# A change to a kernel

A Trainium2 kernel in raw Bass. Each change is traced through the code before it is run; then its result is given, and at the end why.

## The inputs

From the reference program:

~~~python
D_MODEL = 1024
BATCH = 1
SEQ = 256
DEPTH = 2
N_HEADS = 16
HEAD_DIM = D_MODEL // N_HEADS
D_FF = ((8 * D_MODEL // 3 + 127) // 128) * 128
CONV_WIDTH = 3
CHUNK = 64
Q_BLOCK = 128
N_A_LAYERS = DEPTH // 2
N_B_LAYERS = DEPTH - N_A_LAYERS
RMS_EPS = 1e-6
FORGET_BIAS = 3.0
N_MIXERS = 2
N_ATTN_LAYERS = (DEPTH + 1) // 2
N_REC_LAYERS = DEPTH // 2
HEAD_DIM_2 = 64
N_HEADS_2 = D_MODEL // HEAD_DIM_2
N_KV_HEADS = 2
GROUP = N_HEADS_2 // N_KV_HEADS
ATTN_WIDTH = N_HEADS_2 * HEAD_DIM_2
KV_WIDTH = N_KV_HEADS * HEAD_DIM_2
ATTN_IN = 2 * ATTN_WIDTH + 2 * KV_WIDTH
WINDOW = 128
ATTN_BLOCK = 128
ROPE_THETA = 500000.0
ROPE_DIM = HEAD_DIM_2 // 4
REC_HEADS = 8
REC_KEY_DIM = 128
REC_VALUE_DIM = D_MODEL // REC_HEADS
FORGET_DIM = REC_HEADS * REC_KEY_DIM
REC_WIDTH = REC_HEADS * REC_VALUE_DIM
REC_IN = 2 * FORGET_DIM + 2 * REC_WIDTH
REC_CHUNK = 32
NORM_EPS = 1e-6
_drawn_inputs = setup_inputs
def setup_inputs(seed=0):
    out = dict(first_inputs(seed))
    for name, value in second_inputs(seed + 1).items():
        if name != "x":
            out[name + "_2"] = value
    return out
def setup_inputs(seed=0):
    import zlib
    import numpy as np
    out = dict(_drawn_inputs(seed))
    spreads = {}
    factors = {'pre_norm_w_2': 3.141,
     'post_norm_w_2': 4.831,
     'attn_sinks_2': 5.254,
     'rec_lb_logits_2': 2.802,
     'rec_gnorm_w_2': 27.207,
     'attn_b_out_2': 8.0}
    for name, (base, spread) in spreads.items():
        noise = np.random.default_rng([zlib.crc32(name.encode()), seed]).standard_normal(out[name].shape)
        drawn = base * np.exp(spread * noise) if base else spread * noise
        out[name] = __import__('jax').numpy.asarray(drawn.astype(out[name].dtype))
    for name, factor in factors.items():
        out[name] = (out[name] * factor).astype(out[name].dtype)
    return out
~~~

## The kernel

This version passes the check below. Parts that the changes do not touch are left out, as marked.

~~~python
from contextlib import ExitStack
import numpy as np
import concourse.bass as bass
from concourse import mybir
F32 = mybir.dt.float32
F32R = mybir.dt.float32r
BF16 = mybir.dt.bfloat16
I32 = mybir.dt.int32
I8 = mybir.dt.int8
ALU = mybir.AluOpType
ACT = mybir.ActivationFunctionType
AX = mybir.AxisListType
P = 128
D = 1024
T = 256
TT = T // P
KT = D // P
# ... lines 18 to 20 left out
FF = 2816
NJ = FF // 256
# ... lines 23 to 27 left out
ROPE_HALF = 8
# ... lines 29 to 61 left out
def build(nc, stream, pvec, post_g, x_in, wf, bf, b_in, b_out, sinks, gnorm, pos, out):
    with ExitStack() as ctx:
# ... lines 64 to 71 left out
        xT_hi, xT_lo = xT[:, :, 0, :], xT[:, :, 1, :]
        oT_hi = sb("oT_hi", [P, KT, T], F32R)
# ... lines 74 to 81 left out
        arena = sb("arena", [P, 11264])
        ident = sb("ident", [P, P])
# ... lines 84 to 100 left out
        ang = sb("ang", [P, 4, TT, ROPE_HALF])
        cosin = sb("cosin", [P, 2, TT, ROPE_HALF])
# ... lines 103 to 112 left out
        psC = ctx.enter_context(nc.psum_tensor("psC", [P, 4, 512], F32))
        psD = ctx.enter_context(nc.psum_tensor("psD", [P, 4, 512], F32))
# ... lines 115 to 120 left out
        half_lo = sem("half_lo")
        first_x = sem("first_x")
        first_rows = sem("first_rows")
        last_rows_new = sem("last_rows_new")
        hi_done = sem("hi_done")
        lo_done = sem("lo_done")
        unit_done = sem("unit_done")
# ... lines 128 to 157 left out
        kv_lo_done = sem("kv_lo_done")
        rows_done = sem("rows_done")
        xT_turned = sem("xT_turned")
        xT_hi_done = sem("xT_hi_done")
        xT_lo_done = sem("xT_lo_done")
        h_new = sem("h_new")
# ... lines 164 to 167 left out
        rope = {n: sem(f"rope_{n}") for n in ("arg", "sin", "applied", "turned", "copied")}
        gate = {n: sem(f"gate_{n}") for n in ("z", "tanh", "made")}
        ffn = [{n: sem(f"ffn{i}_{n}") for n in ("upper", "lower", "added", "scaled", "centre", "tap1", "gate", "up", "gelu", "g", "g_hi", "g_lo")} for i in range(2)]
        rec = {n: sem(f"rec_{n}") for n in ("bound", "bounds", "sigmoid", "silu", "cleared", "ready", "decayed", "total", "level", "cross", "crossed",
# ... lines 172 to 226 left out
        def col(name, i=0, n=1):
            return pv[:, PV[name] + i:PV[name] + i + n]
# ... lines 229 to 236 left out
        def squares(n, tt, c):
            steps_ = post_steps(n // 2) if n % 2 else post_steps(1)
            return 2 * TT * n + steps_.index((tt, c)) + 1
# ... lines 240 to 247 left out
            return psD[:, 2 * tt + c, :]
        def xpart(n, b):
# ... lines 250 to 255 stand in the diff
            return ap.rearrange("p (b t) -> p b t", t=P)
        def diagonal(ap):
# ... lines 258 to 265 left out
        def _(sp):
            def quarter(q):
                cols = slice(512 * q, 512 * q + 512)
                sp.dma_start(raw[:, 0, cols], stream[0, :, cols]).then_inc(quarter_loaded[q], 16)
# ... lines 270 to 276 left out
            def load(u, slot):
                sp.wait_ge(lo_done, u - RAW + 1)
# ... lines 279 to 285 left out
            for tt in range(TT):
                for c in range(2):
# ... lines 288 to 290 left out
                    sp.wait_ge(h_new, 2 * TT * 5 + 2 * tt + c + 1)
                    cols = slice(768 if (tt, c) == (1, 1) else 512 * c, 512 * c + 512)
                    sp.dma_start(out[0, tt * P:tt * P + P, cols], h[:, tt, cols]).then_inc(stored, 16)
            sp.wait_ge(stored, 16 * (2 * TT + 1))
        @block.gpsimd
        def _(pool):
            nc.gpsimd.memset(ident[:, :], 0.0).then_inc(pool_step, 1)
# ... lines 298 to 346 left out
            for dst, src in ((wf_sb[:, :, 0:H], wf), (wf_sb[:, :, 32:F2], wf), (bf_sb[0:H, :], bf), (bf_sb[32:F2, :], bf),
                             (sink_bc[:, :], sinks.partition_broadcast(P)), (gn_bc[:, :], gnorm.partition_broadcast(P))):
                pool.dma_start(dst, src).then_inc(small_loaded, 16)
            pool.dma_start(gbc[:, :], post_g[0].partition_broadcast(P)).then_inc(gbc_loaded, 16)
            pool.dma_start(pv[:, PV["conv"]:NPV], pvec[:, PV["conv"]:NPV]).then_inc(conv_loaded, 16)
            def next_gain(i):
                pool.wait_ge(h_new, 2 * TT * i)
# ... lines 354 to 383 left out
        def _(act):
# ... lines 385 to 389 left out
            nsplit = [0]
            def split_hi(u, slot, raw_slot, loads, peeled):
# ... lines 392 to 394 left out
                nc.scalar.activation(w_hi[:, slot, :], raw[:, raw_slot, :], ACT.Copy).then_inc(hi_done, 1)
            def split_to(n):
                for u in range(nsplit[0], min(n, NU)):
                    split_hi(u, u % HL, u % RAW, whole_loads(u), True)
                nsplit[0] = max(nsplit[0], min(n, NU))
            def split_quarter(u, q):
                cols = slice(512 * q, 512 * q + 512)
# ... lines 402 to 409 left out
            def split_half(u, i):
                cols = slice(1024 * i, 1024 * i + 1024)
                if i == 0:
                    assert u == nsplit[0]
                    act.wait_ge(raw_loaded[u % RAW], 16 * whole_loads(u))
                    act.wait_ge(unit_done, u - HL + 1)
                nc.scalar.activation(w_hi[:, u % HL, cols], raw[:, u % RAW, cols], ACT.Copy).then_inc(hi_done if i else half_hi, 1)
                if i:
                    nsplit[0] = u + 1
            def early_quarter(u, q):
                cols = slice(512 * q, 512 * q + 512)
                if u < EARLY:
                    act.wait_ge(quarter_loaded[4 * u + q], 16)
                elif q == 0:
                    act.wait_ge(raw_loaded[u % RAW], 16 * whole_loads(u))
                nc.scalar.activation(w_hi[:, u, cols], raw[:, u, cols], ACT.Copy).then_inc(hi_done if q == 3 else quarter_hi, 1)
                nsplit[0] = u + 1
            def mean_square(n, tt, c, src, junk):
                nc.scalar.activation(junk, src, ACT.Square, scale=D ** -0.5,
# ... lines 429 to 431 left out
            def pre(n, gain):
# ... lines 433 to 442 stand in the diff
                    ins.then_inc(xT_hi_done, 1)
                    if n == 0:
                        early_quarter(0, b)
                    if n in SECOND and b in (1, 2):
                        split_half(SECOND[n], b - 1)
            def pre_square(n, tt, c):
                if n == 0:
                    act.wait_ge(x_loaded[tt], 16)
                else:
                    act.wait_ge(h_new, 2 * TT * (n - 1) + 2 * tt + c + 1)
                nc.scalar.activation(junk(tt, c), h[:, tt, 512 * c:512 * c + 512], ACT.Square, scale=D ** -0.5,
                                     accum_out=st[:, 2 * n, c, tt:tt + 1]).then_inc(norm_ss, 1)
            def pre_squares(n, tt):
# ... lines 456 to 464 stand in the diff
                    act.wait_ge(*rows_wait(i, tt, c))
# ... lines 466 to 468 left out
            def evac(name, c, dst, n):
                chunk_wait(name, c)
                act.wait_ge(row_scale, TT * n + 2)
                nc.scalar.activation(dst, bank(E0[name] + c, 1), ACT.Copy, scale=st[:, 2 * n, 4, 1:2]).then_inc(chunk_freed_s, 1)
            def conv_ffn(layer):
# ... lines 474 to 481 stand in the diff
                        act.wait_ge(f["scaled"], 2 * j + g + 1)
                        for a in range(2):
                            at = PV["conv"] + layer * 176 + (2 * j + a) * 8 + g * 4
                            ins = nc.scalar.activation(cv[:, par, g, a, :], xs[:, g, a, :], ACT.Identity,
                                                       scale=pv[:, bass.ds(at + 2, 1)], bias=pv[:, bass.ds(at + 3, 1)])
                        ins.then_inc(f["centre"], 1)
                def lower(j, up_done):
                    for g in range(2):
# ... lines 490 to 494 left out
                        nc.scalar.activation(x_low[:, g], psC[:, at:at + 2, T:2 * T], ACT.Copy).then_inc(f["lower"], 1)
# ... lines 496 to 499 left out
                def gate_hi(j, par, peeled):
# ... lines 501 to 503 left out
                    nc.scalar.activation(gT_hi[:, par].rearrange("p a t -> p (a t)"), gf, ACT.Copy).then_inc(f["g_hi"], 1)
                def chunk(j):
# ... lines 506 to 515 left out
                    if j < NJ - 1:
                        split_to(u0 + 3 * j + 5)
# ... lines 518 to 523 stand in the diff
                        def split(k):
                            first = u0 + 3 * (3 + par) + k
# ... lines 526 to 533 left out
                nsplit[0] = u0 + 3 * (NJ - 2) + 2
                for j in (NJ - 2, NJ - 1):
                    chunk(j)
            def stick():
# ... lines 538 to 552 left out
                def out_hi(p):
                    act.wait_ge(s["out"], p + 1)
                    nc.scalar.activation(oT_hi[:, p, :], psD[:, 2 * (p % 2), 0:T], ACT.Copy).then_inc(s["ohi"], 1)
                def values_evac(g):
# ... lines 557 to 559 left out
                    for tt in range(TT):
                        ins = nc.scalar.activation(vt[:, tt, 256 * g:256 * g + 256], bank(e, 0)[:, 256 * tt:256 * tt + 256], ACT.Copy,
                                                   scale=st[:, 0, 4, tt:tt + 1])
# ... lines 563 to 590 left out
            def probs_turned(w, p):
# ... lines 592 to 595 left out
                nc.scalar.activation(pair_pT[w][p % 2], psD[:, 2 * (p % 2):2 * (p % 2) + 2, 0:384], ACT.Copy).then_inc(s["pT"], 1)
            def fox():
                s = sm[0]
                u0 = U0["fox_kv"]
                def out_hi(p):
                    act.wait_ge(s["out"], p + 1)
                    nc.scalar.activation(oT_hi[:, p, :], psD[:, 2 * (p % 2), 0:T], ACT.Copy).then_inc(s["ohi"], 1)
                def values_evac(g):
# ... lines 604 to 606 left out
                    for tt in range(TT):
                        ins = nc.scalar.activation(vt[:, tt, 256 * g:256 * g + 256], bank(e, 0)[:, 256 * tt:256 * tt + 256], ACT.Copy,
                                                   scale=st[:, 4, 4, tt:tt + 1])
# ... lines 610 to 621 left out
            def window():
                s = sm[1]
                u0 = U0["at_z"]
                def gate_tanh(i):
# ... lines 626 to 628 left out
                    for a in range(2):
                        nc.scalar.activation(gate_th[:, a, :], zT[:, 2 * i + a, :], ACT.Tanh, bias=half_bz[:, 2 * i + a:2 * i + a + 1],
                                             scale=0.5)
# ... lines 632 to 635 left out
                def out_hi(p):
                    act.wait_ge(s["gated"], p + 1)
                    nc.scalar.activation(oT_hi[:, p, :], gated_t[:, p % 2, :], ACT.Copy).then_inc(s["ohi"], 1)
# ... lines 639 to 669 left out
            nc.scalar.activation(neg_tri_r[:, :], neg_tri[:, :], ACT.Copy).then_inc(consts_act, 1)
            act.wait_ge(ones_made, 1)
            nc.scalar.activation(neg_ones_r[:, :], neg_ones[:, :], ACT.Copy).then_inc(consts_act, 1)
# ... lines 673 to 694 left out
            nc.scalar.activation(wf_hi, wf_sb, ACT.Copy).then_inc(consts_act, 1)
            act.wait_ge(consts_pool, N_CONSTS)
            nc.scalar.activation(sel_r, sel, ACT.Copy).then_inc(forget["sel"], 1)
# ... lines 698 to 719 left out
            nc.scalar.activation(bout, bout_row, ACT.Copy, scale=-1.0).then_inc(bias_split, 1)
# ... lines 721 to 730 left out
            nc.scalar.activation(lbv[:, 2, :], lbv[:, 0, :], ACT.Sigmoid, scale=-1.0).then_inc(rec["bounds"], 1)
            def sigmoids(c):
# ... lines 733 to 735 left out
                nc.scalar.activation(kk[:, half], LV[:, half], ACT.Sigmoid, scale=-1.0).then_inc(rec["sigmoid"], 1)
# ... lines 737 to 759 left out
            nc.scalar.activation(sc_cross, cross_banks.rearrange("p b n -> p (b n)"), ACT.Copy).then_inc(rec["crossed"], 1)
# ... lines 761 to 765 left out
            def out_hi(b):
                for tt in range(TT):
                    act.wait_ge(rec["turned"], 2 * b + tt + 1)
                    nc.scalar.activation(oT_hi[:, 4 * b:4 * b + 4, tt * P:tt * P + P], blocks4(turned_bank(tt, b)),
                                         ACT.Copy).then_inc(rec["ohi"], 1)
# ... lines 771 to 784 left out
        def _(dve):
# ... lines 786 to 793 left out
            nsplit = [0]
            def split_lo(u, slot, raw_slot):
                dve.wait_ge(hi_done, u + 1)
                V.tensor_tensor(w_lo[:, slot, :], raw[:, raw_slot, :], w_hi[:, slot, :].bitcast(F32),
                                ALU.subtract).then_inc(lo_done, 1)
            def split_to(n):
                for u in range(nsplit[0], min(n, NU)):
                    split_lo(u, u % HL, u % RAW)
                nsplit[0] = max(nsplit[0], min(n, NU))
            def split_quarter(u, q):
                cols = slice(512 * q, 512 * q + 512)
                if q == 0:
                    assert u == nsplit[0]
                    dve.wait_ge(hi_done, u + 1)
                ins = V.tensor_tensor(w_lo[:, u % HL, cols], raw[:, u % RAW, cols], w_hi[:, u % HL, cols].bitcast(F32), ALU.subtract)
                if q == 3:
                    ins.then_inc(lo_done, 1)
# ... lines 811 to 820 stand in the diff
                if i:
                    nsplit[0] = u + 1
            def early_quarter(u, q):
                cols = slice(512 * q, 512 * q + 512)
# ... lines 825 to 828 left out
                V.tensor_tensor(w_lo[:, u, cols], raw[:, u, cols], w_hi[:, u, cols].bitcast(F32),
                                ALU.subtract).then_inc(lo_done if q == 3 else quarter_lo, 1)
                nsplit[0] = u + 1
            def half_mean(n, tt):
                at = slice(tt, tt + 1)
                dve.wait_ge(norm_ss, squares(n, tt, 0))
                V.tensor_scalar(st[:, n, 2, at], st[:, n, 0, at], EPS, None, ALU.add).then_inc(norm_half, 1)
            def row_mean(n, tt):
                at = slice(tt, tt + 1)
# ... lines 838 to 840 left out
            def pre(n, gain):
                for b in range(4):
                    if n in SECOND and b == 2:
                        pre_means(n)
# ... lines 845 to 851 stand in the diff
                        early_quarter(0, b)
                    if n in SECOND and b in (1, 2):
                        split_half(SECOND[n], b - 1)
            def pre_means(n):
                stats = st[:, 2 * n]
                dve.wait_ge(norm_ss, squares(2 * n, 1, 1))
                V.scalar_tensor_tensor(stats[:, 3, :], stats[:, 0, :], EPS, stats[:, 1, :], ALU.add, ALU.add).then_inc(pre_mean, 1)
            def pre_diagonals(n):
# ... lines 860 to 862 left out
                for tt in range(TT):
                    V.tensor_scalar(scale_diag[:, tt * P:tt * P + P], ident[:, :], st[:, 2 * n, 4, tt:tt + 1], None,
# ... lines 865 to 868 left out
            def post(i):
                n = 2 * i + 1
                dve.wait_ge(gbc_loaded, 16 * (i + 1))
                def gain(tt, c):
                    cols = slice(512 * c, 512 * c + 512)
                    dve.wait_ge(norm_ss, squares(n, tt, c))
                    V.tensor_tensor(hn[:, tt, cols], o_bank(i, tt, c), gbc[:, cols], ALU.mult).then_inc(norm_gain, 1)
                def update(tt, c):
                    cols = slice(512 * c, 512 * c + 512)
                    dve.wait_ge(norm_gain, 2 * TT * i + 2 * tt + c + 1)
                    dve.wait_ge(norm_scale, TT * i + tt + 1)
                    V.scalar_tensor_tensor(h[:, tt, cols], hn[:, tt, cols], st[:, n, 4, tt:tt + 1], h[:, tt, cols], ALU.mult,
                                           ALU.add).then_inc(h_new, 1)
# ... lines 882 to 884 left out
                gain(0, 1)
                update(0, 0)
                update(0, 1)
                if i != 4:
                    gain(1, 0)
                half_mean(n, 1)
                row_mean(n, 1)
                if i == 4:
                    gain(1, 0)
                gain(1, 1)
# ... lines 895 to 902 stand in the diff
                else:
                    update(1, 0)
                    dve.wait_ge(norm_gain, 2 * TT * i + 4)
                    for lo, hi, signal in ((512, 768, last_rows_new), (768, 1024, h_new)):
                        V.scalar_tensor_tensor(h[:, 1, lo:hi], hn[:, 1, lo:hi], st[:, n, 4, 1:2], h[:, 1, lo:hi], ALU.mult,
                                               ALU.add).then_inc(signal, 1)
# ... lines 909 to 916 left out
            def evac_features(name, c, dst, scale=None, signal=None, first=0):
                chunk_wait(name, c)
                for b in range(2):
                    k = 4 * (c - first) + 2 * b
                    src, out_ = along(bank(E0[name] + c, b)), dst[:, k:k + 2, :]
# ... lines 922 to 925 left out
                    if signal is not None and b == 0:
                        ins.then_inc(signal, 1)
                ins.then_inc(chunk_freed_v, 1)
                if signal is not None:
                    dve.wait_ge(chunk_freed_v, V_FREED[E0[name] + c])
                    V.memset(st[:, 0, 3, :], 0.0).then_inc(signal, 1)
# ... lines 932 to 1001 left out
            def stick():
# ... lines 1003 to 1020 left out
                    V.tensor_tensor(st_klo[p], part, st_khi[p].bitcast(F32), ALU.subtract).then_inc(s["split"], 1)
                def out_lo(p):
# ... lines 1023 to 1028 stand in the diff
                    split_to(u0 + 3 * g + 5)
                    keep(2 * g)
# ... lines 1031 to 1053 left out
            def normalize(w, p):
                s = sm[w]
                pair = slice(2 * p, 2 * p + 2)
# ... lines 1057 to 1062 left out
                    ins = V.tensor_tensor(part, part, bc(rsum[:, w, pair, q], b - a), ALU.mult)
                ins.then_inc(s["norm"], 1)
# ... lines 1065 to 1071 stand in the diff
                dve.wait_ge(unit_done, U0["fox_kv"] + 2 * g + 1)
                V.tensor_tensor(kT[:, 2 * g:2 * g + 2, :], along(bank(E0["fox_kv"] + 2 * g, 0)), row_bc, ALU.mult).then_inc(chunk_freed_v, 1)
            def fox():
                s = sm[0]
                u0 = U0["fox_kv"]
                def out_lo(p):
                    dve.wait_ge(s["ohi"], p + 1)
                    V.tensor_tensor(oT_lo[:, p, :], psD[:, 2 * (p % 2), 0:T], oT_hi[:, p, :].bitcast(F32), ALU.subtract).then_inc(s["olo"], 1)
# ... lines 1080 to 1101 left out
            def keys_and_values():
                e = E0["at_kv"]
                dve.wait_ge(unit_done, U0["at_kv"] + 1)
                for tt in range(TT):
                    kv, r = bank(e, tt), st[:, 8, 4, tt:tt + 1]
# ... lines 1107 to 1111 left out
                dve.wait_ge(rope["sin"], 1)
# ... lines 1113 to 1115 left out
                V.tensor_copy(kdup[:, :, :, 1, :], keys).then_inc(rope["applied"], 1)
# ... lines 1117 to 1122 left out
            def rotate_queries(c):
                dve.wait_ge(chunk_freed_v, V_FREED[E0["at_q"] + c])
                rope_rows(8 * c, 8, 4 + 16 * c).then_inc(rope["applied"], 1)
            def copy_turned(c):
                dve.wait_ge(rope["turned"], c + 1)
                for b in range(2):
                    src = psD[:, b, :] if c == 0 else psC[:, 2 * b + 1, :]
# ... lines 1130 to 1133 left out
                ins.then_inc(rope["copied"], 1)
            def window():
# ... lines 1136 to 1151 left out
                def out_lo(p):
                    dve.wait_ge(s["ohi"], p + 1)
                    V.tensor_tensor(oT_lo[:, p, :], gated_t[:, p % 2, :], oT_hi[:, p, :].bitcast(F32), ALU.subtract).then_inc(s["olo"], 1)
# ... lines 1155 to 1205 left out
            def rope_angles():
# ... lines 1207 to 1214 left out
                settle(V.tensor_scalar(ang[:, 1, :, :], ang[:, 1, :, :], MAGIC, None, ALU.subtract))
# ... lines 1216 to 1219 left out
                for piece in (c1, c2, c3):
                    settle(V.scalar_tensor_tensor(ang[:, 0, :, :], ang[:, 1, :, :], -piece, ang[:, 0, :, :], ALU.mult, ALU.add))
                settle(V.tensor_scalar(ang[:, 2, :, :], ang[:, 0, :, :], 3.1415925, -3.1415925, ALU.min, ALU.max))
                settle(magnitude(ang[:, 1, :, :], ang[:, 2, :, :]))
                V.tensor_scalar(ang[:, 3, :, :], ang[:, 1, :, :], -1.0, float(np.float32(np.pi / 2)), ALU.mult,
                                ALU.add).then_inc(rope["arg"], 1)
            V.memset(ones_row[:, :], 1.0)
# ... lines 1227 to 1237 stand in the diff
            split_to(U0["ffn0"] + 1)
            post(0)
# ... lines 1240 to 1315 left out
            V.tensor_tensor(lbv[:, 0, :], col("lb1", 0, 8), col("lb0", 0, 8), ALU.subtract).then_inc(rec["bound"], 1)
            def head(ap, k):
                return ap[:, T * k:T * k + T]
            def gates(c):
# ... lines 1320 to 1324 left out
                ins.then_inc(rec["ready"], 1)
            q_all = qT[:, :, :].rearrange("p k t -> p (k t)")
            QA = X[0]
            def first_queries(c):
                half = slice(1024 * c, 1024 * c + 1024)
                dve.wait_ge(rec["silu"], c + 1)
                dve.wait_ge(rec["ready"], c + 1)
                V.tensor_tensor(QA[:, half], q_all[:, half], keep_f[:, half], ALU.mult).then_inc(rec["decayed"], 1)
            def decay(n):
# ... lines 1334 to 1337 left out
                q4, k4 = level_view(QA, m), level_view(kk, m)
                V.tensor_tensor(q4[:, :, 1, :], q4[:, :, 1, :], total[:, :, 0:1].to_broadcast([P, nb, m]), ALU.mult)
                V.tensor_tensor(k4[:, :, 0, :], k4[:, :, 0, :], total[:, :, 1:2].to_broadcast([P, nb, m]),
                                ALU.mult).then_inc(rec["decayed"], 1)
            def block_totals():
                for n in range(1, 7):
                    total = totals[n - 1].rearrange("p (b two) -> p b two", two=2)
                    V.tensor_tensor(totals[n], total[:, :, 0], total[:, :, 1], ALU.mult).then_inc(rec["total"], 1)
                    dve.wait_ge(rec["total"], n)
            tiles = sc_diag.rearrange("p (g t) -> p g t", t=P)
            def pick_diagonal():
                dve.wait_ge(consts_pool, N_CONSTS)
                dve.wait_ge(rec["level"], 1)
                dve.wait_ge(rec["cleared"], 1)
                for half in range(2):
                    ins = V.copy_predicated(tiles[:, 8 * half:8 * half + 8, :], mask_level[:, 0, :].unsqueeze(1).to_broadcast([P, 8, P]),
                                            psD_rows[:, half, :].rearrange("p (g t) -> p g t", t=P))
                ins.then_inc(rec["picked"], 1)
# ... lines 1356 to 1370 left out
            evac_features("rec_f", 1, kT)
            split_to(rq + 3)
# ... lines 1373 to 1386 stand in the diff
            decay(2)
            pick(2)
# ... lines 1389 to 1403 left out
            def gain_gate(c):
                dve.wait_ge(rec["silu"], c + 3)
                part = hn[:, :, 512 * c:512 * c + 512].rearrange("p t (h v) -> p t h v", v=P)
                gain = gn_bc[:, :].unsqueeze(1).unsqueeze(1).to_broadcast([P, TT, 4, P])
                V.tensor_tensor(part, part, gain, ALU.mult).then_inc(rec["gate"], 1)
# ... lines 1409 to 1429 left out
            def out_lo(b):
                for tt in range(TT):
                    dve.wait_ge(rec["ohi"], 2 * b + tt + 1)
                    V.tensor_tensor(oT_lo[:, 4 * b:4 * b + 4, tt * P:tt * P + P], blocks4(turned_bank(tt, b)),
                                    oT_hi[:, 4 * b:4 * b + 4, tt * P:tt * P + P].bitcast(F32), ALU.subtract).then_inc(rec["olo"], 1)
# ... lines 1435 to 1452 left out
        def _(pe):
# ... lines 1454 to 1461 left out
            def transposes(n, tt, ks):
                for k in ks:
                    if n == 0 and k == 0:
# ... lines 1465 to 1474 stand in the diff
                    stay_warm(psD[:, 3, 0:P], 7, ident)
                    for tt in range(TT):
                        transposes(0, tt, range(KT))
                    stay_warm(psD[:, 3, 0:P], 2, ident)
                    return
                transposes(n, 0, range(KT))
                stay_warm(xpart(n, 3)[:, T + P:2 * T], 10, neg_tri_r)
# ... lines 1482 to 1487 left out
            def x_hi_wait(n, b):
                pe.wait_ge(xT_hi_done, xt_base(n) + b + 1)
# ... lines 1490 to 1494 left out
            def x_lo_wait(n, b):
                pe.wait_ge(xT_lo_done, xt_base(n) + b + 1)
# ... lines 1497 to 1500 left out
            def features_half(u, uslot, e, half, xt):
                hi = w_hi[:, uslot, :].rearrange("p (k n) -> p k n", k=4)
                lo = w_lo[:, uslot, :].rearrange("p (k n) -> p k n", k=4)
                pe.wait_ge(lo_done, u + 1)
# ... lines 1505 to 1512 left out
            def up_wide(u, uslot, half, e, half_done, banks_free):
                hi = w_hi[:, uslot, :].rearrange("p (k n) -> p k n", k=4)
                lo = w_lo[:, uslot, :].rearrange("p (k n) -> p k n", k=4)
                pe.wait_ge(lo_done, u + 1)
                for a in range(4):
                    if half == 0 and a % 2 == 0 and banks_free[a // 2] is not None:
                        pe.wait_ge(*banks_free[a // 2])
                    for k in range(4):
# ... lines 1521 to 1523 left out
                        ins = MM(psC[:, up_bank(e, a), 0:T], lo[:, k, a * P:a * P + P], xT[:, kk_, 0, :], start=False,
                                 stop=(kk_ == KT - 1), skip_group_check=True)
# ... lines 1526 to 1528 left out
            def features_first(u0, e, xt, n):
                for half in range(2):
# ... lines 1531 to 1537 stand in the diff
                        return psC[:, 2 * (e % 2) + a // 2, (a % 2) * T:(a % 2) * T + T]
                    for b in range(2 * half, 2 * half + 2):
                        if b == 3:
                            spread_scales(n)
                            pe.wait_ge(lo_done, u + 1)
                        for kk_ in (2 * b, 2 * b + 1):
                            x_k_wait(n, kk_)
                            k = kk_ % 4
                            for a in range(4):
# ... lines 1547 to 1560 stand in the diff
                    e = E0[name] + c
                    wait_banks(e)
                    if pre_n is not None and c == 0:
# ... lines 1564 to 1570 stand in the diff
            def token_rows(u, out, half, tt, xt):
                hi = unit_hi(u).rearrange("p (k n) -> p k n", k=4)
                lo = unit_lo(u).rearrange("p (k n) -> p k n", k=4)
                for k in range(4):
                    kk_ = 4 * half + k
                    ins = product3(out, (xt[0][:, kk_, tt * P:tt * P + P], xt[1][:, kk_, tt * P:tt * P + P]),
                                   (hi[:, k, :], lo[:, k, :]), start=(kk_ == 0), stop=(kk_ == KT - 1))
                return ins
            def tokens_half(u, outs, half, xt):
                pe.wait_ge(lo_done, u + 1)
# ... lines 1581 to 1583 left out
            def narrow_first(u, e, xt, n):
                hi, lo = (a(u).rearrange("p (k n) -> p k n", k=KT) for a in (unit_hi, unit_lo))
                pe.wait_ge(lo_done, u + 1)
                for tt in range(TT):
                    out, rows = bank(e, tt)[:, 0:256], slice(tt * P, tt * P + P)
                    for b in range(4):
                        for k in (2 * b, 2 * b + 1):
                            if tt == 0:
                                x_k_wait(n, k)
# ... lines 1593 to 1603 stand in the diff
                    e = E0[name] + c
                    wait_banks(e)
                    for half in range(2):
                        tokens_half(U0[name] + 2 * c + half, [bank(e, tt) for tt in range(TT)], half, xt)
            def quartered(u, e, xt):
                hi, lo = (a(u).rearrange("p (k n) -> p k n", k=KT) for a in (unit_hi, unit_lo))
                outs_ = [bank(e, 0)[:, a * T:a * T + T] for a in range(2)]
                def weights_lo(b):
                    if b < 3:
                        pe.wait_ge(quarter_lo, 3 * u + b + 1)
                    else:
                        pe.wait_ge(lo_done, u + 1)
                def weights_hi(b):
                    if b < 3:
                        pe.wait_ge(quarter_hi, 3 * u + b + 1)
# ... lines 1619 to 1625 stand in the diff
                        if u == 0:
                            x_k_wait(0, k)
# ... lines 1628 to 1639 left out
            def conv_ffn(layer):
# ... lines 1641 to 1643 left out
                def down_part(d, u, uslot, par, tt, c, first=False, last=False):
                    hi = w_hi[:, uslot, :].rearrange("p (k n) -> p k n", k=2)
                    lo = w_lo[:, uslot, :].rearrange("p (k n) -> p k n", k=2)
                    pe.wait_ge(lo_done, u + 1)
# ... lines 1648 to 1686 left out
                def last_two(i, tt, c):
                    d = NJ - 2 + i
                    return down_part(d, u + 5 + i, (u + 5 + i) % HL, d % 2, tt, c, last=(i == 1))
# ... lines 1690 to 1698 stand in the diff
                a, half = part // 2, part % 2
                if part == 0:
                    wait_banks(e)
                    pe.wait_ge(lo_done, u + 1)
                hi, lo = (w(u).rearrange("p (k n) -> p k n", k=KT) for w in (unit_hi, unit_lo))
                out = bank(e, 0)[:, a * T:a * T + T]
                for k in range(4 * half, 4 * half + 4):
                    ins = product3(out, (hi[:, k, a * P:a * P + P], lo[:, k, a * P:a * P + P]), (xT_hi[:, k, :], xT_lo[:, k, :]),
                                   start=(k == 0 and a == 0), stop=(k == KT - 1))
                if part == 3:
                    ins.then_inc(unit_done, 1)
            def tokens_piece(e, u, part):
# ... lines 1711 to 1716 stand in the diff
                rows = slice(tt * P, tt * P + P)
                for k in range(4 * half, 4 * half + 4):
                    ins = product3(out, (xT_hi[:, k, rows], xT_lo[:, k, rows]), (hi[:, k, :], lo[:, k, :]),
                                   start=(k == 0 and tt == 0), stop=(k == KT - 1))
                if part == 3:
                    ins.then_inc(unit_done, 1)
            def out_piece(i, u0, c, tt, tiles, first):
                u = u0 + (2 if tiles[0] >= 4 else 0) + c
                pe.wait_ge(lo_done, u + 1)
                hi, lo = (w(u).rearrange("p (k n) -> p k n", k=4) for w in (unit_hi, unit_lo))
                rows = slice(tt * P, tt * P + P)
# ... lines 1728 to 1739 left out
            def turn_probs(w, p):
                s = sm[w]
                pe.wait_ge(s["norm"], p + 1)
                for r in range(2):
                    for b in range(3):
                        cols = slice(P * b, P * b + P)
# ... lines 1746 to 1852 left out
            def fox():
# ... lines 1854 to 1875 left out
                def forget_product():
                    pe.wait_ge(consts_dve, 2)
                    out = psD[0:F2, 2, 0:T]
                    for b in range(4):
# ... lines 1880 to 1883 left out
                        pe.wait_ge(kv_lo_done, b + 1)
# ... lines 1885 to 1887 left out
                pe.wait_ge(kv_lo_done, 4)
# ... lines 1889 to 1943 left out
            def window():
# ... lines 1945 to 1954 left out
                def logits(p):
                    if p >= 2:
                        pe.wait_ge(s["gated"], p - 1)
                    if p == 4:
                        pe.wait_ge(rope["copied"], 2)
# ... lines 1960 to 1963 left out
                def turn_queries():
                    pe.wait_ge(rope["applied"], 3)
# ... lines 1966 to 1969 left out
                    ins.then_inc(rope["turned"], 1)
                def out_ready(p):
                    pe.wait_ge(s["olo"], p)
                pe.wait_ge(rope["copied"], 1)
# ... lines 1974 to 2056 left out
            pe.wait_ge(rope["applied"], 2)
# ... lines 2058 to 2065 left out
            ins.then_inc(rope["turned"], 1)
# ... lines 2067 to 2072 left out
            def level_diagonal():
                pe.wait_ge(rec["ready"], 2)
# ... lines 2075 to 2123 left out
            for name, c in (("rec_i", 0), ("rec_i", 1), ("rec_z", 0), ("rec_z", 1)):
                e = E0[name] + c
                wait_banks(e)
                for half in range(2):
                    u = U0[name] + 2 * c + half
                    pe.wait_ge(lo_done, u + 1)
# ... lines 2130 to 2136 left out
            def last_rows(u, tt):
# ... lines 2138 to 2140 left out
                pe.wait_ge(lo_done, U0["rec_o"] + u + 1)
# ... lines 2142 to 2155 left out
SECOND = {1: U0["ffn0"] + 1, 2: U0["fox_q"] + 1, 3: U0["ffn1"] + 1, 5: U0["rec_f"] + 1}
HALVED = list(SECOND.values())
def whole_loads(u):
    return u // RAW + (u % RAW >= EARLY)
def xt_base(n):
    return 4 * n
# ... lines 2162 to 2167 left out
def ffn_units(up, down):
    cols = np.stack([up[:, :FF].reshape(D, NJ, 256), up[:, FF:].reshape(D, NJ, 256)], axis=2)
# ... lines 2170 to 2214 left out
~~~

## The check

Each version is built for the chip and then run in the instruction-level simulator with its race detector on. The run must end, and the outputs must be finite and agree with the reference within bounds. A version can fail by a data race, a semaphore race, a deadlock, NaN or inf, wrong values, a read of memory that it has not written, or a refusal by the build. The simulator fills memory that was never written with NaN and refuses most reads of bytes that still belong to an earlier tile.

## Change 1, to the kernel above

~~~diff
--- before.py
+++ after.py
@@ -250,6 +250,9 @@
             if n % 2:
                 return psD[:, b, :]
             return psC[:, 2 * ((E_FIRST[n] + 1) % 2) + b, :] if b < 2 else psD[:, b - 2, :]
+        def xtile(n, k):
+            b, at = (k // 2, (k % 2) * T) if n == 0 else (k % 4, (k // 4) * T)
+            return xpart(n, b)[:, at:at + T]
         def spread_bank(n):
             return psD[:, 0 if n % 2 else 3, 0:T]
         def blocks(ap):
@@ -433,10 +436,9 @@
                 for b in range(4):
                     if n in SECOND and b in (1, 2):
                         pre_square(n, 1, b - 1)
-                    act.wait_ge(xT_turned, KT * TT * n + KT + 2 * b + 2)
-                    src = xpart(n, b)
                     for k in (2 * b, 2 * b + 1):
-                        ins = nc.scalar.activation((oT_hi if n == 2 else xT_hi)[:, k, :], src[:, (k % 2) * T:(k % 2) * T + T], ACT.Copy,
+                        act.wait_ge(xT_turned, KT * TT * n + KT + (k + 1 if n else 2 * b + 2))
+                        ins = nc.scalar.activation((oT_hi if n == 2 else xT_hi)[:, k, :], xtile(n, k), ACT.Copy,
                                                    scale=col(gain, k))
                         if k == 0:
                             ins.then_inc(first_x, 1)
@@ -456,9 +458,11 @@
                 for c in range(2):
                     pre_square(n, tt, c)
             def keys_x(b):
-                act.wait_ge(xT_lo_done, xt_base(2) + b + 1)
+                act.wait_ge(xT_lo_done, xt_base(2) + 4)
+                if b > 1:
+                    act.wait_ge(kv_lo_done, b - 1)
                 for k in (2 * b, 2 * b + 1):
-                    ins = nc.scalar.activation(xT_hi[:, k, :], xpart(2, b)[:, (k % 2) * T:(k % 2) * T + T], ACT.Copy, scale=col("kv", k))
+                    ins = nc.scalar.activation(xT_hi[:, k, :], xtile(2, k), ACT.Copy, scale=col("kv", k))
                 ins.then_inc(kv_hi_done, 1)
             def post(i):
                 for tt, c in post_steps(i):
@@ -474,8 +478,6 @@
                 f, u0, e0 = ffn[layer], U0[f"ffn{layer}"], E0[f"ffn{layer}"]
                 if layer == 0:
                     act.wait_ge(conv_loaded, 16)
-                    act.wait_ge(rope["arg"], 1)
-                    nc.scalar.activation(cosin[:, :, :, :], ang[:, 2:4, :, :], ACT.Sin).then_inc(rope["sin"], 1)
                 act.preload_act_table_set("gelu_apprx_tanh_and_others")
                 def centre(j, par):
                     for g in range(2):
@@ -518,6 +520,10 @@
                     gate_hi(j, j % 2, True)
                 for j in range(3):
                     chunk(j)
+                    if layer == 0 and j == 1:
+                        act.wait_ge(rope["arg"], 1)
+                        nc.scalar.activation(cosin[:, :, :, :], ang[:, 2:4, :, :], ACT.Sin).then_inc(rope["sin"], 1)
+                        act.preload_act_table_set("gelu_apprx_tanh_and_others")
                 with act.Fori(0, (NJ - 5) // 2) as i:
                     for par in range(2):
                         j = 2 * i + (3 + par)
@@ -811,10 +817,9 @@
                     nsplit[0] = u + 1
             def split_half(u, i):
                 cols = slice(1024 * i, 1024 * i + 1024)
-                if i:
+                if i or u not in HALVED:
                     dve.wait_ge(hi_done, u + 1)
                 else:
-                    assert u == nsplit[0]
                     dve.wait_ge(half_hi, HALVED.index(u) + 1)
                 V.tensor_tensor(w_lo[:, u % HL, cols], raw[:, u % RAW, cols], w_hi[:, u % HL, cols].bitcast(F32),
                                 ALU.subtract).then_inc(lo_done if i else half_lo, 1)
@@ -845,7 +850,7 @@
                     dve.wait_ge(xT_hi_done, xt_base(n) + b + 1)
                     for k in (2 * b, 2 * b + 1):
                         hi, lo = (oT_hi, oT_lo) if n == 2 else (xT_hi, xT_lo)
-                        ins = V.scalar_tensor_tensor(lo[:, k, :], xpart(n, b)[:, (k % 2) * T:(k % 2) * T + T], col(gain, k),
+                        ins = V.scalar_tensor_tensor(lo[:, k, :], xtile(n, k), col(gain, k),
                                                      hi[:, k, :].bitcast(F32), ALU.mult, ALU.subtract)
                     ins.then_inc(xT_lo_done, 1)
                     if n == 0:
@@ -895,8 +900,7 @@
                 if i < 5:
                     dve.wait_ge(norm_gain, 2 * TT * i + 3)
                     dve.wait_ge(norm_scale, TT * i + 2)
-                    for q, signal in ((0, first_rows), (1, h_new)):
-                        cols = slice(256 * q, 256 * q + 256)
+                    for cols, signal in ((slice(0, P), first_rows), (slice(P, 512), h_new)):
                         V.scalar_tensor_tensor(h[:, 1, cols], hn[:, 1, cols], st[:, n, 4, 1:2], h[:, 1, cols], ALU.mult,
                                                ALU.add).then_inc(signal, 1)
                     update(1, 1)
@@ -1023,6 +1027,8 @@
                     dve.wait_ge(s["ohi"], p + 1)
                     V.tensor_tensor(oT_lo[:, p, :], psD[:, 2 * (p % 2), 0:T], oT_hi[:, p, :].bitcast(F32), ALU.subtract).then_inc(s["olo"], 1)
                 queries(0)
+                for i in range(2):
+                    split_half(u0 + 2, i)
                 split_to(u0 + 4)
                 for g in range(4):
                     keys(g)
@@ -1065,7 +1071,7 @@
             def keys_x(b):
                 dve.wait_ge(kv_hi_done, b + 1)
                 for k in (2 * b, 2 * b + 1):
-                    ins = V.scalar_tensor_tensor(xT_lo[:, k, :], xpart(2, b)[:, (k % 2) * T:(k % 2) * T + T], col("kv", k),
+                    ins = V.scalar_tensor_tensor(xT_lo[:, k, :], xtile(2, k), col("kv", k),
                                                  xT_hi[:, k, :].bitcast(F32), ALU.mult, ALU.subtract)
                 ins.then_inc(kv_lo_done, 1)
             def fox_keys(g):
@@ -1227,11 +1233,10 @@
             V.memset(eps_t[:, :], EPS).then_inc(consts_dve, 1)
             dve.wait_ge(pv_loaded, 16)
             pre(0, "sb_pre")
+            pre_means(0)
             for q in range(4):
                 early_quarter(1, q)
-            pre_means(0)
             pre_diagonals(0)
-            split_to(3)
             pre_spread(0)
             stick()
             dve.wait_ge(small_loaded, 16 * 6)
@@ -1373,14 +1378,14 @@
             gates(1)
             split_to(rq + 4)
             evac_features("rec_q", 0, qT)
+            block_totals()
             split_to(ri + 1)
             first_queries(0)
             evac_features("rec_q", 1, qT)
             split_to(ri + 2)
             first_queries(1)
+            pick_diagonal()
             split_to(ri + 3)
-            pick_diagonal()
-            block_totals()
             decay(1)
             pick(1)
             split_to(ri + 4)
@@ -1465,10 +1470,9 @@
                         pe.wait_ge(x_loaded[tt], 16)
                     if n and tt and k == 0:
                         pe.wait_ge(first_rows, n)
-                    elif n and k % 4 == 2 * tt * (k < 4):
+                    elif n and k in ((0, 4), (1, 4))[tt]:
                         pe.wait_ge(h_new, 2 * (TT * (n - 1) + tt) + k // 4 + 1)
-                    at = (k % 2) * T + tt * P
-                    nc.tensor.transpose(xpart(n, k // 2)[:, at:at + P], h[:, tt, k * P:k * P + P], ident[:, :]).then_inc(xT_turned, 1)
+                    nc.tensor.transpose(xtile(n, k)[:, tt * P:tt * P + P], h[:, tt, k * P:k * P + P], ident[:, :]).then_inc(xT_turned, 1)
             def turn(n):
                 if n == 0:
                     pe.wait_ge(ident_made, 1)
@@ -1531,7 +1535,7 @@
                     u = u0 + half
                     hi, lo = (a(u).rearrange("p (k n) -> p k n", k=4) for a in (unit_hi, unit_lo))
                     if half:
-                        pe.wait_ge(half_lo, HALVED.index(u) + 1)
+                        pe.wait_ge(half_lo, HALVED.index(u) + 2)
                     else:
                         pe.wait_ge(lo_done, u + 1)
                     def out(a):
@@ -1547,14 +1551,14 @@
                                 MM(out(a), hi[:, k, a * P:a * P + P], xt[0][:, kk_, :], start=(kk_ == 0 and a % 2 == 0), stop=False,
                                    skip_group_check=True)
                                 MM(out(a), lo[:, k, a * P:a * P + P], xt[0][:, kk_, :], start=False, stop=False, skip_group_check=True)
-                        if b == 0:
-                            transposes(n, 1, range(4, KT))
                         x_lo_wait(n, b)
                         for kk_ in (2 * b, 2 * b + 1):
                             k = kk_ % 4
                             for a in range(4):
                                 ins = MM(out(a), hi[:, k, a * P:a * P + P], xt[1][:, kk_, :], start=False, stop=(kk_ == KT - 1),
                                          skip_group_check=True)
+                        if b < 2:
+                            transposes(n, 1, (2 * b + 4, 2 * b + 5))
                     ins.then_inc(unit_done, 1)
             def features(name, n, xt, pre_n=None):
                 for c in range(n):
@@ -1564,7 +1568,7 @@
                         features_first(U0[name], e, xt, pre_n)
                         continue
                     if pre_n == 2 and c == 1:
-                        pe.wait_ge(kv_lo_done, 2)
+                        pe.wait_ge(kv_lo_done, 3)
                     for half in range(2):
                         u = U0[name] + 2 * c + half
                         features_half(u, u % HL, e, half, xt)
@@ -1593,11 +1597,11 @@
                             MM(out, xt[0][:, k, rows], hi[:, k, :], start=(k == 0), stop=False, skip_group_check=True)
                             MM(out, xt[0][:, k, rows], lo[:, k, :], start=False, stop=False, skip_group_check=True)
                         if tt == 0:
-                            if b == 0:
-                                transposes(n, 1, range(4, KT))
                             x_lo_wait(n, b)
                         for k in (2 * b, 2 * b + 1):
                             ins = MM(out, xt[1][:, k, rows], hi[:, k, :], start=False, stop=(k == KT - 1), skip_group_check=True)
+                        if tt == 0 and b < 2:
+                            transposes(n, 1, (2 * b + 4, 2 * b + 5))
                 ins.then_inc(unit_done, 1)
             def tokens(name, n, xt):
                 for c in range(n):
@@ -1619,7 +1623,7 @@
                     else:
                         pe.wait_ge(hi_done, u + 1)
                 for b in range(4):
-                    if u and b == 3:
+                    if u and b == 2:
                         spread_scales(0)
                     weights_hi(b)
                     for k in (2 * b, 2 * b + 1):
@@ -1690,9 +1694,9 @@
                 for c in range(2):
                     last_two(0, 0, c)
                 last_two(0, 1, 0)
-                last_two(0, 1, 1).then_inc(unit_done, 1)
                 for c in range(2):
                     last_two(1, 0, c).then_inc(rows_done, 1)
+                last_two(0, 1, 1).then_inc(unit_done, 1)
                 last_two(1, 1, 0).then_inc(rows_done, 1)
                 last_two(1, 1, 1).then_inc(unit_done, 1)
             def features_piece(e, u, part):
@@ -1711,6 +1715,11 @@
                 tt, half = part // 2, part % 2
                 if part == 0:
                     wait_banks(e)
+                    if u == 2:
+                        pe.wait_ge(half_lo, 1)
+                    else:
+                        pe.wait_ge(lo_done, u + 1)
+                if u == 2 and part == 1:
                     pe.wait_ge(lo_done, u + 1)
                 hi, lo = (w(u).rearrange("p (k n) -> p k n", k=KT) for w in (unit_hi, unit_lo))
                 out = bank(e, 0)[:, 256 * tt:256 * tt + 256]
~~~

### Trace

1. The hunks in order:
- `xtile` is new. For n=0 it keeps the old map. Otherwise tile k sits in bank k%4, half k//4.
- ACT `pre` waits on `xT_turned` per tile.
- ACT `keys_x` waits on `xT_lo_done` +4 and on `kv_lo_done` b-1.
- The Sin activation moves to after `chunk(1)` of layer 0.
- DVE `split_half` accepts a unit outside `HALVED`.
- DVE `pre` and `keys_x` read `xtile`.
- `first_rows` covers columns 0:128 and `h_new` covers 128:512.
- `stick` splits unit u0+2 in halves.
- `pre_means(0)` moves earlier, and `split_to(3)` goes.
- `block_totals()` moves to after `evac_features("rec_q", 0, qT)`, and `pick_diagonal()` moves before `split_to(ri + 3)`.
- `transposes` gets new waits and addresses.
- The `half_lo` wait is index+2.
- Late transposes are issued in pairs in `features_first` and `narrow_first`.
- `features` waits for `kv_lo_done` 3.
- `spread_scales(0)` runs at b==2.
- `last_two` is reordered.
- `tokens_piece` waits on `half_lo` for u==2.

2. Can PE write a bank that ACT or DVE is reading in `pre`? With n=1 the tiles occupy psD[0..3]. ACT tile 0 waits for 16+8+1=25, so PE may then be writing tile 1 in bank 1 while ACT reads bank 0. Tiles 2 and 3 behave the same way. Tiles 4 and 5 (banks 0, 1) are turned for tt=1 after `x_lo_wait(n, 0)`. By then ACT and DVE have both finished tiles 0 and 1. Tiles 6 and 7 (banks 2, 3) follow `x_lo_wait(n, 1)`. ACT b=2 waits for 29 and 30 and then reads banks 0 and 1, while DVE b=1 reads banks 2 and 3. At b=3 the roles sit in banks 2,3 against 0,1. No overlap appears.

3. Does `spread_scales(n)` overwrite tile 4 for odd n? It writes psD bank 0, columns 0:256, at b==3. The end of b==2 passed `x_lo_wait(n, 2)`, so tiles 0, 1, 4 and 5 are all consumed. ACT and DVE then use banks 2 and 3. For even n the spread bank is psD[3], outside `xpart`, which uses psD[0] and psD[1].

4. Earlier use of psD by even n: tiles 2 and 3 for tt=0 now reach psD[0] and psD[1] after only `h_new` of update(0,0). If the previous output lies in those banks, DVE issues `gain(0, 1)` before `update(0, 0)`, and each gain waits for the matching ACT squares. Those reads are in front of the increment in DVE's FIFO.

5. Row waits for tt=1: k=0 takes `first_rows` n, which covers columns 0:128. k=1 takes `h_new` 2(2(n-1)+1)+1, covering 128:512. k=4 takes one more, update(1,1). For tt=0, k=0 and k=4 take +1 and +2. Every column read is covered.

6. `keys_x`: ACT b=0 reads banks 0 and 1 after all DVE lo reads of `pre(2)`. ACT b=2 reads banks 0 and 1 again and waits for `kv_lo_done` 1; b=3 waits for 2. Chunk 1 of fox_q overwrites the psC pair that holds tiles 0, 1, 4 and 5. These are free after DVE keys_x(2), count 3, which is the new wait. The caller lines are left out, so a cycle can be neither shown nor excluded there.

7. `half_lo`: unit 2 contributes count 1, then the `HALVED` units contribute 2, 3 and on, matching index+2. `tokens_piece` part 0 reads k=0..3, which is columns 0:1024 and the first half. Part 1 waits for `lo_done` 3 before columns 1024:2048. `split_half(2, 0)` waits for `hi_done` 3, and setting `nsplit[0]` to 3 makes the next `split_to(u0 + 4)` take unit 3 if u0 is 0. `queries(0)` needs the spread, issued by PE in unit 1 before the unit-2 piece, so no cycle shows.

8. Start: `pre_means(0)` now precedes the DVE quarters of unit 1. It needs only ACT squares. `spread_scales(0)` at b==2 needs the diagonals, which follow quarters that ACT supplies without waiting for PE's unit 1. This closes.

9. `last_two`: d=9 for tt=1, c=1 (bank 3) comes after d=10 for tt=0 (banks 0, 1). Readers released by `rows_done` 1 and 2 touch banks 0 and 1. The third `rows_done` releases bank 2 while PE writes only bank 3. Each bank still receives d=9 before d=10. `unit_done` keeps unit order.

10. Sin: `rope["arg"]` was awaited even earlier before, and the consumer waits for `rope["sin"]`. The gelu set is preloaded again before the loop. A later Sin adds no dependency on PE.

11. `block_totals()` at n=1 reads `totals[0]`, whose definition is left out. The recurrence folds pairs of `totals[n-1]`, and `first_queries` multiplies by `keep_f`, the per-token decay. So `totals[0]` is in all likelihood `keep_f`, made by DVE `gates(c)`, whose last line is `ins.then_inc(rec["ready"], 1)`. Which wait covers that read? Before the change, `first_queries(0)` and `first_queries(1)` executed `dve.wait_ge(rec["ready"], c + 1)`, reaching 2, ahead of `block_totals`. Now the order is `gates(1)`, `split_to(rq + 4)`, `evac_features("rec_q", 0, qT)`, `block_totals()`.

12. Does another wait cover it? `split_to` waits only for `hi_done`, an ACT increment fed by loads that depend on lo splits of earlier units. `evac_features` waits for PE's chunk 0 of rec_q (units rq and rq+1), whose weights precede rq+3. With `signal=None` it has no self wait. The visible PE wait on `ready` 2 is in `level_diagonal`, which has no printed place before that chunk. The other `ready` waits on DVE now follow `block_totals`. The Trainium skill states that the DRAIN does not make a same-engine read-after-write safe; it also notes that one intervening DVE op hid the effect when measured, so values may survive. The kernel, however, waits on its own semaphores over such distances: `first_queries` waits for `ready` across an evacuation, `update` waits for `norm_gain`, and `block_totals` waits after each fold. The first fold has lost its cover.

13. `pick_diagonal` keeps its own waits on `level` and `cleared`; moving it before a split only changes time. `decay(1)` still follows the totals.

14. Forecast: the bank remapping, the riskiest part by size, closes through the per-tile waits and `kv_lo_done` 3. The remaining fault is the unwaited read of the decays in `block_totals`, present on every schedule if `totals[0]` is what `gates(1)` writes. A data race report is the likely first failure. The hidden definition leaves real room for a pass.

Verdict before the run: it fails with a data race (chance of passing: 42 in 100).

### Result

The version failed with a data race.

~~~text
RaceCondition: Single-core race (core 0)
READ(arena) without proper synchronization with prior op WRITE(arena) which is DVE instruction #860, but this READ is only synchronized with DVE instructions through #854.
Prior Instruction I-3416 : DVE TensorScalarPtr out=[dt.float32@arena_set+1536:[[11264, 128], [1, 256]]] in=[dt.float32@arena_set+1536:[[11264, 128], [1, 256]], dt.float32@lbv_set+22:[[40, 128], [1, 1]], dt.float32@lbv_set+14:[[40, 128], [1, 1]]] op0=AluOpType.mult reverse0=False op1=AluOpType.add reverse1=False apply_transpose=False is_tensor_scalar_addr=False is_scalar_tensor_tensor=False is_tensor_tensor_scan=False negate_second_output=False 
Current Instruction I-3425 : DVE TensorTensor out=[dt.float32@kT_set:[[2048, 128], [1, 1024]]] in=[dt.float32@arena_set:[[11264, 128], [2, 1024]], dt.float32@arena_set+1:[[11264, 128], [2, 1024]]] op=AluOpType.mult  update:S[rec_total]++1
~~~

## Trying a fix

Steps 11 and 12 found this. READ I-3425 is the first fold of `block_totals`, pairing `arena` columns into `kT_set`; WRITE I-3416, DVE #860 at offset 1536, is likely from `gates(1)`; cover ends at #854. A wait for `rec["ready"]` 2 keeps the early fold.

~~~diff
--- before.py
+++ after.py
@@ -1346,4 +1346,5 @@
                                 ALU.mult).then_inc(rec["decayed"], 1)
             def block_totals():
+                dve.wait_ge(rec["ready"], 2)
                 for n in range(1, 7):
                     total = totals[n - 1].rearrange("p (b two) -> p b two", two=2)
~~~

Both `gates` calls stand ahead of the fold in the DVE stream, so count 2 is already on its way and the wait cannot close a cycle. It is the cover that `first_queries(1)` gave before the change. What may still show is hidden behind this race: an unseen reader of `kT`, which the folds now overwrite earlier, or the earlier `pick_diagonal` waiting for a PE product queued behind unit ri+2. A pass is more likely than not. Chance of passing: 80 in 100.

The patched version passed the check.

The passing run confirms that the wait closes the reported race, and that neither forecast doubt, an unseen reader of `kT` or the earlier `pick_diagonal`, fails the check; the patched version was not run on a chip. The patch cures the fault and keeps `block_totals()` ahead of both `first_queries`, so no part of the change is lost. Naming `gates(1)` as the writer, and placing `gates(0)` ahead, rests on left-out lines.

## Why change 1 failed

The deciding rule is that a same-engine read-after-write on the Vector engine needs a wait or an explicit drain; the message reports the missing synchronization, and the Trainium skill's VectorE page says that the DRAIN after every DVE op does not make such a read safe. Before the change, the `ready` waits in the two `first_queries` calls ran ahead of the fold and supplied that wait. Harm on a chip is unclear: the page measured stale reads between consecutive DVE ops, and one intervening DVE op removed them. Here a split and an evacuation stand between.

The trace in hindsight. The forecast was right. Step 11 decided it by asking which wait covers the read of the decays, and step 12 by finding that both `first_queries` waits now come later. The guess that `totals[0]` is `keep_f` rested on left-out lines; the message settles that the fold reads what the multiply-add with `lbv` operands wrote in `arena`. The patched version keeps the bank remapping, the `half_lo` counts, the `last_two` order and the moved Sin, and it passed, so none of these hunks fails the check; the run tested them only together. Steps 4, 6 and 7 leaned on unprinted callers or constants (`o_bank`, the `keys_x` callers, `u0`); the cycle that step 6 left open did not show. Step 10 said too much with "A later Sin adds no dependency on PE": in ACT's queue the Sin now stands behind `chunk(0)` and `chunk(1)`, whose work consumes PE's products, so `rope["sin"]` comes to depend on PE through them. The passing run shows that no deadlock follows.

To carry over. When a block on the Vector engine moves ahead of another, list the waits that the other block performed and check whether the moved block's reads of earlier Vector results depended on them, since program order on that engine does not by itself order a read after the completion of an earlier write.
